# A change to a kernel

A Trainium2 kernel in raw Bass. Each change is traced through the code before it is run; then its result is given, and at the end why.

## The inputs

From the reference program:

~~~python
D_MODEL = 1024
BATCH = 1
SEQ = 512
DEPTH = 1
DEC_BATCH = 8
DEC_SEQ = 8
PAST_LEN = 2048
PAGE_SIZE = 128
MIX_W = D_MODEL
ATT_W = MIX_W // 2
SGU_W = MIX_W - ATT_W
N_ATT_HEADS = 8
D_V = ATT_W // N_ATT_HEADS
D_QK = D_V // 2
N_SGU_GROUPS = 8
SGU_GC = SGU_W // N_SGU_GROUPS
CHUNK = 128
IN_W = 3 * ATT_W + 2 * SGU_W
N_EXPERT_GROUPS = 4
EXPERTS_PER_GROUP = 4
N_EXPERTS = N_EXPERT_GROUPS * EXPERTS_PER_GROUP
TOP_K_IN_GROUP = 2
D_EXPERT = D_MODEL // 2
Q_BLOCK = 128
KV_PAGES_PER_STEP = 8
EPS = 1e-6
kernel_name = "hymba_diffattn_sgu_hmoe_step"
F32 = jnp.float32
_drawn_inputs = setup_inputs
def setup_inputs(seed: int = 0) -> dict:
    key = jax.random.key(seed)
    ks = iter(jax.random.split(key, 48))
    def nrm(shape, scale):
        return jax.random.normal(next(ks), shape, F32) * scale
    n_pages = PAST_LEN // PAGE_SIZE
    n_pool = (5 * DEC_BATCH * n_pages) // 4
    page_table = jax.random.permutation(next(ks), n_pool)[:DEC_BATCH * n_pages].reshape(DEC_BATCH, n_pages).astype(jnp.int32)
    L = DEPTH
    return {
        "x_prompt": nrm((BATCH, SEQ, D_MODEL), 1.0),
        "x_sample": nrm((DEC_BATCH, DEC_SEQ, D_MODEL), 1.0),
        "cache_k": nrm((L, n_pool, PAGE_SIZE, N_ATT_HEADS, 2 * D_QK), 1.0),
        "cache_v": nrm((L, n_pool, PAGE_SIZE, N_ATT_HEADS, D_V), 1.0),
        "page_table": page_table,
        "c_prompt": nrm((BATCH, D_MODEL), 1.0),
        "c_sample": nrm((DEC_BATCH, D_MODEL), 1.0),
        "w_ada": nrm((L, D_MODEL, 6 * D_MODEL), 0.5 * D_MODEL ** -0.5),
        "b_ada": nrm((L, 6 * D_MODEL), 0.02),
        "g_pre_mix": 1.0 + nrm((L, D_MODEL), 0.05),
        "g_post_mix": 1.0 + nrm((L, D_MODEL), 0.05),
        "g_pre_ffn": 1.0 + nrm((L, D_MODEL), 0.05),
        "g_post_ffn": 1.0 + nrm((L, D_MODEL), 0.05),
        "w_in": nrm((L, D_MODEL, IN_W), D_MODEL ** -0.5),
        "lam_q1": nrm((L, D_QK), 0.1),
        "lam_k1": nrm((L, D_QK), 0.1),
        "lam_q2": nrm((L, D_QK), 0.1),
        "lam_k2": nrm((L, D_QK), 0.1),
        "g_subln": 1.0 + nrm((L, D_V), 0.05),
        "sgu_ln_g": 1.0 + nrm((L, SGU_W), 0.05),
        "sgu_ln_b": nrm((L, SGU_W), 0.02),
        "sgu_ws": nrm((L, N_SGU_GROUPS, CHUNK, CHUNK), CHUNK ** -0.5),
        "sgu_bs": 1.0 + nrm((L, N_SGU_GROUPS, CHUNK), 0.02),
        "w_out": nrm((L, MIX_W, D_MODEL), MIX_W ** -0.5),
        "w_rg": nrm((L, D_MODEL, N_EXPERT_GROUPS), D_MODEL ** -0.5),
        "b_rg": nrm((L, N_EXPERT_GROUPS), 0.01),
        "w_re": nrm((L, D_MODEL, N_EXPERTS), D_MODEL ** -0.5),
        "b_re": nrm((L, N_EXPERTS), 0.01),
        "w_gate": nrm((L, N_EXPERTS, D_MODEL, D_EXPERT), D_MODEL ** -0.5),
        "w_up": nrm((L, N_EXPERTS, D_MODEL, D_EXPERT), D_MODEL ** -0.5),
        "w_down": nrm((L, N_EXPERTS, D_EXPERT, D_MODEL), D_EXPERT ** -0.5),
    }
def setup_inputs(seed=0):
    import zlib
    import numpy as np
    out = dict(_drawn_inputs(seed))
    spreads = {}
    factors = {'g_post_ffn': 4.085,
     'lam_q1': 3.72,
     'lam_k1': 4.334,
     'lam_q2': 3.919,
     'lam_k2': 3.804,
     'sgu_bs': 4.377,
     'b_re': 7.126}
    for name, (base, spread) in spreads.items():
        noise = np.random.default_rng([zlib.crc32(name.encode()), seed]).standard_normal(out[name].shape)
        drawn = base * np.exp(spread * noise) if base else spread * noise
        out[name] = __import__('jax').numpy.asarray(drawn.astype(out[name].dtype))
    for name, factor in factors.items():
        out[name] = (out[name] * factor).astype(out[name].dtype)
    return out
~~~

## The kernel

This version passes the check below. Parts that the changes do not touch are left out, as marked.

~~~python
import math
from contextlib import ExitStack
import numpy as np
import concourse.bass as bass
from concourse import mybir
ALU = mybir.AluOpType
ACT = mybir.ActivationFunctionType
F32 = mybir.dt.float32
I32 = mybir.dt.int32
AX = mybir.AxisListType.X
P = 128
D = 1024
KC = D // P
SEQ = 512
SB, ST, NS = 8, 8, 64
TOK = SEQ + NS
NT = 5
# ... lines 18 to 26 left out
BIG = 1e37
UNIT = 4096
MAIN = NE
FIXED = 2
WIDE = 7
HALF = P // 2
# ... lines 33 to 38 stand in the diff
    return e < FIXED or e % 2 == 0
def rows(t):
    return P if t < 4 else NS
def constant_table():
# ... lines 43 to 62 left out
    row = (p // 16) * ST + t
# ... lines 64 to 74 left out
    at, parts = {}, []
# ... lines 76 to 78 left out
        at[name] = (n, a.shape[1])
# ... lines 80 to 86 left out
class Layout:
    RING, X, HT, MP = 0, 6 * UNIT, 6 * UNIT + 5120, 6 * UNIT + 9728
    QKT, V, MIX, CST = MP + 4096, MP + 8704, MP + 11264, MP + 16384
    def __init__(self, sb, ps, where, ncst):
        self.sb, self.ps, self.where = sb, ps, where
        self.small = self.CST + ncst
        self.ring = [sb[:, s * UNIT:(s + 1) * UNIT] for s in range(6)]
# ... lines 94 to 97 left out
        self.mix = self.at(self.MIX, NT * D).rearrange("p (t n) -> p t n", t=NT)
        self.n_small = 0
    def at(self, off, n, p0=0, p1=P):
        return self.sb[p0:p1, off:off + n]
    def cst(self, name, p1=P):
        off, n = self.where[name]
        return self.at(self.CST + off, n, 0, p1)
    def take(self, n):
        off = self.small + self.n_small
        self.n_small += n
        return off
def chain(eng, sem, start=0):
    count = [start]
    def link(ins):
        count[0] += 1
        ins.then_inc(sem, 1)
        eng.wait_ge(sem, count[0])
    link.count = count
# ... lines 116 to 131 left out
class Program:
    def __init__(self, nc, a, o, where, ncst, ctx):
        self.passing = []
        self.nc, self.a, self.o, self.ctx, self.ncst = nc, a, o, ctx, ncst
        sb = ctx.enter_context(nc.sbuf_tensor("sb", [P, Layout.CST + ncst + 528], F32))
        self.PS = ctx.enter_context(nc.psum_tensor("ps", [P, 8, 512], F32))
        self.L = Layout(sb, self.PS, where, ncst)
        L = self.L
# ... lines 140 to 151 left out
        self.mod = nc.dram_tensor("mod_rows", (NS + 1, 6 * D), F32).ap()
        self.h2 = nc.dram_tensor("h2_rows", (TOK, D), F32).ap()
# ... lines 154 to 167 left out
        self.weights = self.lam[:, 100:110].rearrange("p (t j) -> p t j", t=NT)
        self.x1 = L.at(L.X, NT * D).rearrange("p (t n) -> p t n", t=NT)
    def sem(self, name):
        self.passing.append(self.nc.alloc_semaphore(name=name))
        return self.passing[-1]
# ... lines 173 to 180 left out
    def condition(self, block):
        nc, a, L, PS = self.nc, self.a, self.L, self.PS
        c_in, g_in, ws_in, bs_in = (self.sem(n) for n in ("c_in", "g_in", "ws_in", "bs_in"))
        x_ins = [self.sem(f"x_in{t}") for t in range(NT)]
        silu_c, mod_in, mod_in_s = self.sem("silu_c"), self.sem("mod_in"), self.sem("mod_in_s")
        ssq_done, rstd_done, h_done, tr_done, ev_a, ev_d = (self.sem(n) for n in
                                                            ("ssq_done", "rstd_done", "h_done", "tr_done",
                                                             "evac_act", "evac_dve"))
        dchain, pchain = self.sem("dve_chain_a"), self.sem("pool_chain_a")
        self.ev_a, self.ev_d, self.tr_done, self.h_done = ev_a, ev_d, tr_done, h_done
# ... lines 191 to 348 left out
        bank = 7
# ... lines 350 to 377 left out
        nc, a, o, L, PS = self.nc, self.a, self.o, self.L, self.PS
        grp_done, evac_done, post_done, post_ev = (self.sem(n) for n in ("grp_done", "evac_done", "post_done",
                                                                         "post_evac"))
        bn_done, rs_done, vs_ready, u_done, k_out, v_out, vs_out, ln_in = (
            self.sem(n) for n in ("bn_done", "rs_done", "vs_ready", "u_done", "k_out", "v_out", "vs_out", "ln_in"))
        dchain, pchain = self.sem("dve_chain_b"), self.sem("pool_chain_b")
        lam_in, lam_sum, lam_exp = (self.sem(n) for n in ("lam_in", "lam_sum", "lam_exp"))
        self.grp_done, self.evac_done, self.post_ev, self.posts = grp_done, evac_done, post_ev, 3 * NT
        summed = self.sem("summed")
        half = L.mix[0:NS, 3, 0:512]
# ... lines 388 to 432 left out
                pool.tensor_tensor(self.stats[0:n, 11:12], self.stats[0:n, 10:11], L.cst("half", n)[:, 0:1],
                                   ALU.pow).then_inc(rs_done, 1)
# ... lines 435 to 614 left out
        pool.tensor_tensor(ss[0:r], ss[0:r], self.L.cst("half", r)[:, 0:n], ALU.pow).then_inc(done, 1)
    def attend_prompt(self, block):
        nc, a, L, PS = self.nc, self.a, self.L, self.PS
# ... lines 618 to 620 left out
        dchain, pchain, zeroed = self.sem("dve_chain_c"), self.sem("pool_chain_c"), self.sem("c_zeroed")
        n0 = L.X
        pb = [[L.at(n0 + 4096 + 1024 * i + 512 * j, 512) for j in range(2)] for i in range(3)]
        at = [L.at(n0 + 7168 + 512 * i, 512).rearrange("p (b q) -> p b q", b=4) for i in range(2)]
# ... lines 625 to 760 left out
    def attend_sample(self):
        nc, a, L, PS = self.nc, self.a, self.L, self.PS
# ... lines 763 to 767 left out
        dchain, own_st, rs_done, o_own = (self.sem("d_" + n) for n in ("setup", "own_st", "reciprocal", "o_own"))
        n0 = L.X
        past = L.at(n0, PAST)
        S = [L.at(n0 + 2048 + 2112 * i, 2112) for i in range(2)]
        kt = [L.at(n0 + 6272 + 2048 * i, 2048).rearrange("p (h n) -> p h n", h=HP) for i in range(2)]
        at = L.at(n0 + 10368, 17 * NS).rearrange("p (g n) -> p g n", g=17)
# ... lines 774 to 777 left out
        base = L.at(n0 + 12224, NS)
# ... lines 779 to 782 left out
        with nc.Block() as block:
# ... lines 784 to 827 left out
            def _(act):
# ... lines 829 to 837 left out
                def step(b, par, keys, vals):
# ... lines 839 to 856 left out
                    if keys:
                        act.wait_ge(m_ready, b + 1)
                        act.activation(S[par], S[par], ACT.Exp, bias=nm[:, par:par + 1],
                                       accum_out=sums[:, par:par + 1]).then_inc(exp_done, 1)
                looped(act, step)
            @block.vector
            def _(dve):
# ... lines 864 to 881 left out
                def bias_max(b, ch, par):
# ... lines 883 to 885 left out
                    dve.tensor_tensor_reduce(out=S[par][:, 512 * ch:512 * ch + n],
# ... lines 887 to 889 left out
                                             accum_out=mx[:, ch:ch + 1]).then_inc(s_read, 1)
# ... lines 891 to 945 left out
            def _(pe):
# ... lines 947 to 959 left out
                def scores(b, ch, par):
                    bank = PS[:, 4 + (par + ch) % 2, :]
# ... lines 962 to 971 left out
                def weights(f, part, par):
# ... lines 973 to 1038 left out
    def merge(self, block):
        nc, a, L, PS = self.nc, self.a, self.L, self.PS
# ... lines 1041 to 1047 left out
        x_in = [self.sem(f"e_x_in{t}") for t in range(NT)]
        mod_in_s = self.sem("e_mod_in_samples")
        self.table_done, self.order_done = table_done, self.sem("e_order")
        h2_ev2 = self.sem("e_h2_ev_dve")
# ... lines 1052 to 1060 stand in the diff
        st = self.stats
        ss8, ss1, ss2 = st[:, 16:24], self.ssq, self.rstd
        x_of = [a["x_prompt"][0, t * P:(t + 1) * P, :] for t in range(4)] + \
# ... lines 1064 to 1070 stand in the diff
            room[k] += n
            assert room[k] <= 512
            return v
        t4 = lambda x: x.rearrange("p (t n) -> p t n", t=NT)
        eg, ee = t4(take("eg", 20)), t4(take("ee", 20))
        og, o1, o2 = (t4(take(n, 20)) for n in ("og", "o1", "o2"))
        gm, gs, rk = take("gm", 5), take("gs", 5), take("rk", 5)
        m12 = take("m12", 10).rearrange("p (t j) -> p t j", t=NT)
        ws = take("ws", 5)
        hot_all = take("hot", 256)
        hot = hot_all[:, 0:240].rearrange("p (j t e) -> p j t e", j=3, t=NT)
        both = hot_all[:, 160:256]
        prod = take("prod", 80).rearrange("p (t e) -> p t e", t=NT)
        over, ovpre, delta = take("over", 16), take("ovpre", 16), take("delta", 16)
        ovall = take("ovall", 256)
# ... lines 1086 to 1105 stand in the diff
            for i in range(NT):
                sp.wait_ge(x_in[i], 16)
# ... lines 1108 to 1142 stand in the diff
            act.dma_start(g_post, a["g_post_mix"].partition_broadcast(P)).then_inc(mod_in, 16)
            act.dma_start(mod[0], row_of(2)).then_inc(mod_in, 16)
            act.dma_start(self.x1[:, 0, :], x_of[0]).then_inc(x_in[0], 16)
            act.dma_start(g_pre, a["g_pre_ffn"].partition_broadcast(P)).then_inc(mod_in, 16)
            act.dma_start(mod[1], row_of(4)).then_inc(mod_in, 16)
            act.dma_start(mod[2], row_of(3)).then_inc(mod_in, 16)
            for t in range(1, NT):
                act.dma_start(self.x1[0:rows(t), t, :], x_of[t]).then_inc(x_in[t], 16)
            for b in range(SB):
                act.dma_start(osb[ST * b:ST * b + ST].rearrange("t (h d) -> t h d", h=H),
# ... lines 1153 to 1206 stand in the diff
                dve.tensor_tensor(mod[i][0:n], mod[i][0:n], g_post[0:n], ALU.mult)
                link(dve.scalar_tensor_tensor(mod[i + 1][0:n], mod[i + 1][0:n], 1.0, g_pre[0:n], ALU.add, ALU.mult))
            dve.wait_ge(self.table_in, 64)
            link(dve.memset(self.logits, 0.0))
# ... lines 1211 to 1248 stand in the diff
            def bc(x, k):
                return x.unsqueeze(2).to_broadcast([P, NT, k])
            def first_max(dst, vals, top):
                link(dve.tensor_tensor(dst, vals, bc(top, 4), ALU.is_equal))
                link(dve.tensor_tensor(dst, dst, L.cst("desc").unsqueeze(1).to_broadcast([P, NT, 4]), ALU.mult))
                link(dve.tensor_reduce(rk, dst, AX, ALU.max))
# ... lines 1255 to 1285 stand in the diff
            link(dve.tensor_tensor(oa, key.unsqueeze(1).to_broadcast([P, NE, NE]),
                                   key.unsqueeze(2).to_broadcast([P, NE, NE]), ALU.is_gt))
            link(dve.tensor_reduce(key, oa, AX, ALU.add))
            link(dve.tensor_scalar(narrow, key, FIXED + WIDE - 0.5, None, ALU.is_ge))
            dve.scalar_tensor_tensor(place, narrow, float(P * (2 - FIXED - 2 * WIDE + 1)), L.cst("place0"),
                                     ALU.mult, ALU.add).then_inc(dchain, 1)
            link.count[0] += 1
            link(dve.tensor_scalar(narrow, narrow, float(HALF), None, ALU.mult))
            dve.scalar_tensor_tensor(place, key, 2.0 * P, place, ALU.mult, ALU.add).then_inc(dchain, 1)
# ... lines 1295 to 1300 left out
            link(dve.tensor_tensor(oa, over.unsqueeze(1).to_broadcast([P, NE, NE]),
                                   L.cst("earlier").rearrange("p (e f) -> p e f", e=NE), ALU.mult))
            link(dve.tensor_reduce(ovpre, oa, AX, ALU.add))
# ... lines 1304 to 1310 stand in the diff
            link(dve.tensor_tensor(prod, rank, prod, ALU.add))
            link(dve.tensor_tensor(prod, prod, place.unsqueeze(1).to_broadcast([P, NT, NE]), ALU.add))
            link(dve.tensor_tensor(hot[:, 0:2], hot[:, 0:2], prod.unsqueeze(1).to_broadcast([P, 2, NT, NE]), ALU.mult))
# ... lines 1314 to 1321 left out
            dve.tensor_tensor(R, row.unsqueeze(2).to_broadcast([P, 10, P]),
                              L.cst("row").unsqueeze(1).to_broadcast([P, 10, P]), ALU.is_equal).then_inc(picks_done, 1)
            C4 = C.rearrange("p (t j) c -> p t j c", j=2)
            dve.tensor_tensor(C4, C4, L.cst("token").unsqueeze(2).unsqueeze(3).to_broadcast([P, NT, 2, NTILE]),
                              ALU.mult).then_inc(dchain, 1)
# ... lines 1327 to 1334 stand in the diff
            link(dve.tensor_tensor(oa, oa, L.cst("row")[:, 0:NE].unsqueeze(1).to_broadcast([P, NE, NE]), ALU.mult))
            link(dve.tensor_reduce(key, oa, AX, ALU.add))
            dve.tensor_copy(self.ints[:, 80:80 + NE], key).then_inc(self.order_done, 1)
# ... lines 1338 to 1341 left out
            link(dve.tensor_reduce(eid[:, 0:OVER], ob, AX, ALU.add))
            link(dve.tensor_scalar_min(eid[:, 0:OVER], eid[:, 0:OVER], float(NE - 1)))
            link(dve.tensor_copy(eid[:, OVER:OVER + 1], ovpre[:, NE - 1:NE]))
# ... lines 1345 to 1409 stand in the diff
            pe.matmul(PS[:, 7, RK:RK + 96], L.cst("before"), both, start=True, stop=False)
            for d in range(1, NT + 1):
# ... lines 1412 to 1423 stand in the diff
        out = {}
        for name, size in (("xg", D), ("xT", D), ("sg", DE), ("h", DE), ("hT", DE), ("y", D)):
# ... lines 1426 to 1435 stand in the diff
        B = self.expert_buffers()
        full0 = [16 * (STATIC_USES[s] + (s in W_OUT)) for s in range(6)]
        def tile_of(name, par, k, n):
            return B[name][par][:, 0:k * n].rearrange("p (k t) -> p k t", k=k)
        def bank(b, n):
            return PS[:, b, 0:4 * n].rearrange("p (k t) -> p k t", k=4)
# ... lines 1442 to 1450 left out
        def _(sp):
            def store(e, par, n):
                sp.wait_ge(y_a, e + 1)
                sp.wait_ge(y_d, e + 1)
# ... lines 1455 to 1472 left out
        def _(pool):
            def gather(e, par, n):
                if differs(e, 0) and differs(e, 1):
# ... lines 1476 to 1489 stand in the diff
            looped(pool, step)
        @block.scalar
        def _(act):
            def evac_x(e, par, n):
                act.wait_ge(x_tr, e + 1)
                act.activation(tile_of("xT", par, KC, n)[:, 0:4, :], bank(2, n), ACT.Copy).then_inc(xt_a, 1)
            evac_x(0, 0, P)
            def step(e, par, here, ahead, n, before, after):
                if here:
                    act.wait_ge(g_done, e + 1)
                    if differs(e, 0) and differs(e, 1):
                        act.wait_ge(h_done, e - 1)
                    act.activation(B["sg"][par][0:n], PS[P - n:P, 0, :], ACT.Silu).then_inc(sg_done, 1)
                if ahead:
                    evac_x(e + 1, 1 - par, after)
                if differs(e, 0):
                    act.wait_ge(d_done, e)
                    if differs(e, 1) and differs(e, 2):
                        act.wait_ge(y_out[1 - par], 8 * (e - 1 - (1 - par)))
                    act.activation(B["y"][1 - par][0:before, 0:512], PS[0:before, 5, :], ACT.Copy).then_inc(y_a, 1)
                if here:
                    act.wait_ge(h_tr, e + 1)
                    act.activation(tile_of("hT", par, FC, n), bank(4, n), ACT.Copy).then_inc(ht_ev, 1)
# ... lines 1513 to 1522 stand in the diff
                    dve.wait_ge(u_done, e + 1)
                    if differs(e, 0) and differs(e, 1):
# ... lines 1525 to 1531 stand in the diff
                        dve.wait_ge(y_out[1 - par], 8 * (e - 1 - (1 - par)))
                    dve.tensor_copy(B["y"][1 - par][0:before, 512:1024], PS[P - before:P, 6, :]).then_inc(y_d, 1)
            looped(dve, step)
# ... lines 1535 to 1550 stand in the diff
            def gate_up(e, par, n):
                pe.wait_ge(xt_a, e + 1)
                pe.wait_ge(xt_d, e + 1)
                if differs(e, 0):
                    pe.wait_ge(h_done, e)
                x = tile_of("xT", par, KC, n)
                w_gate = weights(EXPERT[par][0], e, par, KC)
                if n == P:
# ... lines 1559 to 1564 stand in the diff
                        last = pe.matmul(PS[n:P, 0, :], x[:, k, :], w_gate[:, k, :], start=k == 0, stop=k == KC - 1)
                        if k == KC - 1:
                            last.then_inc(g_done, 1)
                    last = pe.matmul(PS[0:n, 1, :], x[:, k, :], w_up[:, k, :], start=k == 0, stop=k == KC - 1)
                last.then_inc(u_done, 1)
            def down(e, par, n):
                pe.wait_ge(ht_ev, e + 1)
                if differs(e, 0):
                    pe.wait_ge(y_a, e)
                    pe.wait_ge(y_d, e)
# ... lines 1575 to 1586 left out
                last.then_inc(d_done, 1)
            def step(e, par, here, ahead, n, before, after):
# ... lines 1589 to 1594 left out
                if here:
                    pe.wait_ge(h_done, e + 1)
                    if differs(e, 0):
                        pe.wait_ge(ht_ev, e)
                    if n < P:
                        self.stand_apart(pe)
                    for k in range(FC):
# ... lines 1602 to 1608 stand in the diff
        (ix, xg_in, x_tr, xt, gate, silu, h_done, h_tr, ht, down, y_ready, y_out, up) = (
            self.sem("g_" + n) for n in ("index", "xg_in", "x_tr", "xt", "gate", "silu", "h", "h_tr", "ht", "down",
                                         "y_ready", "y_out", "up"))
        B = self.expert_buffers()
        k3 = lambda x, k: x.rearrange("p (k t) -> p k t", k=k)
        xg, xT, sg, h, hT, y = (B[n][0] for n in ("xg", "xT", "sg", "h", "hT", "y"))
# ... lines 1615 to 1634 left out
        def _(pool):
            def tile(j):
# ... lines 1637 to 1640 left out
                pool.indirect_dma_start(xg, None, self.h2,
                                        bass.IndirectOffsetOnAxis(ap=index, axis=0)).then_inc(xg_in, 16)
            looped(pool, tile)
        @block.scalar
        def _(act):
            def tile(j):
                act.wait_ge(x_tr, j + 1)
                act.activation(xT[:, 0:512], PS[:, 2, :], ACT.Copy).then_inc(xt, 1)
                act.wait_ge(gate, j + 1)
                act.activation(sg, PS[:, 0, :], ACT.Silu).then_inc(silu, 1)
# ... lines 1651 to 1693 left out
    def combine(self, block):
        nc, a, o, L = self.nc, self.a, self.o, self.L
        y_in = [self.sem(f"h_y_in{t}") for t in range(NT)]
        sq, rs, out_done, stored = (self.sem("h_" + n) for n in ("sq", "rs", "out", "stored"))
        dchain, pchain, y_done = self.sem("dve_chain_h"), self.sem("pool_chain_h"), self.sem("h_y")
        yb = [[L.at(D * (2 * t + j), D) for j in range(2)] for t in range(NT)]
        ga, g, scaled = self.ga[0:2], self.ga[2], self.sem("h_scaled")
# ... lines 1701 to 1713 left out
        def _(act):
# ... lines 1715 to 1719 left out
            for t in range(NT):
# ... lines 1721 to 1724 left out
                act.activation(yb[t][1][0:n], yb[t][0][0:n], ACT.Square,
                               accum_out=self.rstd[0:n, t:t + 1]).then_inc(sq, 1)
# ... lines 1727 to 1759 left out
def build(nc, a, o):
    where, table, _ = constant_table()
# ... lines 1762 to 1775 left out
def kernel(**inputs):
# ... lines 1777 to 1779 left out
    _, table, past = constant_table()
# ... lines 1781 to 1788 left out
~~~

## The check

Each version is built for the chip and then run in the instruction-level simulator with its race detector on. The run must end, and the outputs must be finite and agree with the reference within bounds. A version can fail by a data race, a semaphore race, a deadlock, NaN or inf, wrong values, a read of memory that it has not written, or a refusal by the build. The simulator fills memory that was never written with NaN and refuses most reads of bytes that still belong to an earlier tile. The race detector takes semaphore waits and drains, with what follows from them, as order. Queue order serves between TensorE's matmuls and transposes, except in the row-tile case below; on another engine it does not order a compute instruction's write after an earlier compute instruction's read, whatever the distance. It also counts as data races, when nothing orders them, two engines on one PSUM bank and 32-partition quadrant, reads included; two matmuls from different row tiles of one tiling mode into one bank and quadrant; and two Pool instructions in which different Q7 cores both read or both write the same 16 partitions, the cores being counted from each operand's start partition. A wait on an engine's compute instruction covers its earlier compute instructions. Most reads of SBUF or PSUM bytes last written under another tensor's name are refused, padding included.

## Change 1, to the kernel above

~~~diff
--- before.py
+++ after.py
@@ -33,6 +33,7 @@
 OVER = 10
 NTILE = MAIN + OVER
 COLS = (0, 64)
+ORDER = (0, 1, 2, 4, 3)
 def differs(b, value):
     return not isinstance(b, int) or b != value
 def wide(e):
@@ -1052,9 +1053,9 @@
         h2_out2 = self.h2_outs = [h2_out, self.sem("e_h2_out1")]
         dchain, pchain = self.sem("dve_chain_e"), self.sem("pool_chain_e")
         mod = [L.at(L.MP + D * i, D) for i in range(6)]
-        g_post, g_pre = L.at(L.QKT + 2048, D), L.at(L.QKT + 3072, D)
+        g_post, g_pre = L.at(L.QKT + 1536, D), L.at(L.QKT + 2560, D)
         sq = L.at(L.QKT + 4096, 512, 0, NS)
-        hv = [L.at(L.V + D * i, D) for i in range(2)]
+        hv = [L.mix[:, t, :] for t in range(NT)]
         osb = L.at(L.V + 2048, 512, 0, NS)
         mixT = [L.at(L.HT + D * i, D).rearrange("p (k t) -> p k t", k=KC) for i in range(2)]
         h2T = [L.at(L.HT + 2048 + D * i, D).rearrange("p (k t) -> p k t", k=KC) for i in range(2)]
@@ -1064,7 +1065,7 @@
             [a["x_sample"].rearrange("b t n -> (b t) n")]
         r0 = L.QKT + 4096
         buf = {}
-        def take(name, n, base=[r0, L.HT + 4096]):
+        def take(name, n, base=[r0, L.V + 2048]):
             room = buf.setdefault("", [0, 0])
             k = 0 if room[0] + n <= 512 else 1
             v = L.at(base[k] + room[k], n)
@@ -1086,20 +1087,24 @@
         key, narrow, place, filled = (take(n, NE) for n in ("key", "narrow", "place", "filled"))
         slotf = take("slotf", 10).rearrange("p (t j) -> p t j", t=NT)
         eid = take("eid", OVER + 1)
-        G = L.at(L.MIX, 10 * (NTILE + 1)).rearrange("p (n c) -> p n c", n=10)
-        C = L.at(L.MIX + 272, 10 * NTILE).rearrange("p (n c) -> p n c", n=10)
-        row, below = L.at(L.MIX + 536, 10), L.at(L.MIX + 548, 10)
-        R = L.at(L.MIX + 640, 10 * P).rearrange("p (n r) -> p n r", n=10)
+        G = L.at(L.V, 10 * (NTILE + 1)).rearrange("p (n c) -> p n c", n=10)
+        C = L.at(L.V + 272, 10 * NTILE).rearrange("p (n c) -> p n c", n=10)
+        row, below = L.at(L.V + 536, 10), L.at(L.V + 548, 10)
+        R = L.at(L.V + 640, 10 * P).rearrange("p (n r) -> p n r", n=10)
+        self.first_row = L.at(L.HT, NT * P).rearrange("p (t c) -> p t c", t=NT)
+        self.first_done = self.sem("e_first")
         self.ga_in = self.sem("e_ga_in")
-        self.ga = [L.at(L.MIX + 2 * D + D * i, D) for i in range(3)]
+        self.ga = [L.at(L.QKT + 512 + D * i, D) for i in range(3)]
         halves, summed = self.sem("e_halves"), self.sem("e_summed")
-        half = L.mix[0:NS, 3, 0:512]
+        half = L.at(L.V, 512, 0, NS)
         RK = 128
-        table_made = self.sem("e_table_made")
-        def proj_bank(t, c):
-            return 3 if c == 1 - t % 2 else (4 if c else 2)
-        def proj(t, n):
-            return PS[0:n, 2 + t % 2:4 + t % 2, :].rearrange("p b n -> p (b n)")
+        self.x_tr, self.xt_d = self.sem("f_x_tr"), self.sem("f_xt_d")
+        self.picks_done, self.table_made = picks_done, self.sem("e_table_made")
+        self.R, self.C = R, C
+        def proj_bank(i, c):
+            return 3 if c == 1 - i % 2 else (4 if c else 2)
+        def proj(i, n):
+            return PS[0:n, 2 + i % 2:4 + i % 2, :].rearrange("p b n -> p (b n)")
         @block.sync
         def _(sp):
             sp.wait_ge(mod_in, 16 * 5)
@@ -1108,35 +1113,35 @@
             for kind in range(3):
                 self.load_expert(sp, 0, 0, kind)
             self.load_expert(sp, 1, 1, 0)
-            sp.wait_ge(halves, 2)
+            sp.wait_ge(proj_done, 4)
             self.load_expert(sp, 1, 1, 1)
             self.load_expert(sp, 1, 1, 2)
         @block.gpsimd
         def _(pool):
             link = chain(pool, pchain)
-            for t in range(NT):
+            for i, t in enumerate(ORDER):
                 n = rows(t)
                 for s, ready, done in ((ss1, sq1, rs1), (ss2, sq2, rs2)):
-                    pool.wait_ge(ready, t + 1)
+                    pool.wait_ge(ready, i + 1)
                     self.power(pool, link, s[:, t:t + 1], 1, n, 1.0 / D, done)
-                if t == 1:
+                if i == 1:
                     pool.wait_ge(ss_ready, 1)
                     self.power(pool, link, ss8, H, NS, 1.0 / DV, ss_power)
         @block.scalar
         def _(act):
-            def evac_mix(t):
-                n = rows(t)
-                act.wait_ge(tr_done, t + 1)
-                if t >= 2:
-                    act.wait_ge(proj_done, t - 1)
-                act.activation(mixT[t % 2][:, 0:4, 0:n],
+            def evac_mix(i):
+                n = rows(ORDER[i])
+                act.wait_ge(tr_done, i + 1)
+                if i >= 2:
+                    act.wait_ge(proj_done, i - 1)
+                act.activation(mixT[i % 2][:, 0:4, 0:n],
                                PS[:, 0, :].rearrange("p (k t) -> p k t", k=4)[:, :, 0:n], ACT.Copy).then_inc(ev_a, 1)
-            def evac_h2(t):
-                m = rows(t)
-                act.wait_ge(h2_tr, t + 1)
-                if t >= 2:
-                    act.wait_ge(log_done, t - 1)
-                act.activation(h2T[t % 2][:, 0:4, 0:m],
+            def evac_h2(i):
+                m = rows(ORDER[i])
+                act.wait_ge(h2_tr, i + 1)
+                if i >= 2:
+                    act.wait_ge(log_done, i - 1)
+                act.activation(h2T[i % 2][:, 0:4, 0:m],
                                PS[:, 5, :].rearrange("p (k t) -> p k t", k=4)[:, :, 0:m], ACT.Copy).then_inc(h2_ev, 1)
             evac_mix(0)
             row_of = lambda c: self.mod[NS, c * D:(c + 1) * D].partition_broadcast(P)
@@ -1153,54 +1158,52 @@
                               self.o_sample[b].rearrange("(h t) d -> t h d", h=H)).then_inc(o_in, 16)
             for i, c in enumerate((2, 4, 3)):
                 act.dma_start(mod[3 + i][0:NS], self.mod[0:NS, c * D:(c + 1) * D]).then_inc(mod_in_s, 16)
-            for t in range(NT):
+            for i, t in enumerate(ORDER):
                 n = rows(t)
                 if t < 4:
-                    act.wait_ge(proj_done, t + 1)
+                    act.wait_ge(proj_done, sum(u < 4 for u in ORDER[:i + 1]))
                 else:
                     act.wait_ge(summed, 2)
-                if t >= 2:
-                    act.wait_ge(h2_tr, t - 1)
-                    act.wait_ge(h2_out2[t % 2], 16 * (t // 2))
-                act.activation(hv[t % 2][0:n], proj(t, n), ACT.Square, accum_out=ss1[0:n, t:t + 1]).then_inc(sq1, 1)
-                if t >= 1:
-                    evac_h2(t - 1)
-                if t + 1 < NT:
-                    evac_mix(t + 1)
-                act.wait_ge(x1_done, t + 1)
-                act.activation(hv[t % 2][0:n], self.x1[0:n, t, :], ACT.Square,
+                act.activation(hv[t][0:n], proj(i, n), ACT.Square, accum_out=ss1[0:n, t:t + 1]).then_inc(sq1, 1)
+                if i >= 1:
+                    evac_h2(i - 1)
+                if i + 1 < NT:
+                    evac_mix(i + 1)
+                act.wait_ge(x1_done, i + 1)
+                act.activation(hv[t][0:n], self.x1[0:n, t, :], ACT.Square,
                                accum_out=ss2[0:n, t:t + 1]).then_inc(sq2, 1)
-                act.wait_ge(h2_done, t + 1)
-                act.dma_start(self.h2[P * t:P * t + n, :], hv[t % 2][0:n]).then_inc(h2_out2[t % 2], 16)
+                act.wait_ge(h2_done, i + 1)
+                act.dma_start(self.h2[P * t:P * t + n, :], hv[t][0:n]).then_inc(h2_out2[i % 2], 16)
             evac_h2(NT - 1)
             act.wait_ge(exp_in, 1)
             act.activation(eg, eg, ACT.Exp).then_inc(exp_out, 1)
             act.wait_ge(exp_in, 2)
-            act.activation(ee, ee, ACT.Exp).then_inc(exp_out, 1)
-            act.wait_ge(tr_done, NT)
+            act.activation(m12, m12, ACT.Exp).then_inc(exp_out, 1)
+            act.wait_ge(mod_in, 16 * 5)
             act.dma_start(self.ga[0], self.mod[NS, 5 * D:6 * D].partition_broadcast(P)).then_inc(self.ga_in, 16)
             act.dma_start(self.ga[1][0:NS], self.mod[0:NS, 5 * D:6 * D]).then_inc(self.ga_in, 16)
             act.dma_start(self.ga[2], self.a["g_post_ffn"].partition_broadcast(P)).then_inc(self.ga_in, 16)
         @block.vector
         def _(dve):
             link = chain(dve, dchain)
-            def evac_mix(t):
+            def evac_mix(i):
+                n = rows(ORDER[i])
+                dve.wait_ge(tr_done, i + 1)
+                if i >= 2:
+                    dve.wait_ge(proj_done, i - 1)
+                dve.tensor_copy(mixT[i % 2][:, 4:8, 0:n],
+                                PS[:, 1, :].rearrange("p (k t) -> p k t", k=4)[:, :, 0:n]).then_inc(ev_d, 1)
+            def evac_h2(i):
+                n = rows(ORDER[i])
+                dve.wait_ge(h2_tr, i + 1)
+                if i >= 2:
+                    dve.wait_ge(log_done, i - 1)
+                dve.tensor_copy(h2T[i % 2][:, 4:8, 0:n],
+                                PS[:, 6, :].rearrange("p (k t) -> p k t", k=4)[:, :, 0:n]).then_inc(h2_ev2, 1)
+            def read_logits(i):
+                t = ORDER[i]
                 n = rows(t)
-                dve.wait_ge(tr_done, t + 1)
-                if t >= 2:
-                    dve.wait_ge(proj_done, t - 1)
-                dve.tensor_copy(mixT[t % 2][:, 4:8, 0:n],
-                                PS[:, 1, :].rearrange("p (k t) -> p k t", k=4)[:, :, 0:n]).then_inc(ev_d, 1)
-            def evac_h2(t):
-                n = rows(t)
-                dve.wait_ge(h2_tr, t + 1)
-                if t >= 2:
-                    dve.wait_ge(log_done, t - 1)
-                dve.tensor_copy(h2T[t % 2][:, 4:8, 0:n],
-                                PS[:, 6, :].rearrange("p (k t) -> p k t", k=4)[:, :, 0:n]).then_inc(h2_ev2, 1)
-            def read_logits(t):
-                n = rows(t)
-                dve.wait_ge(log_done, t + 1)
+                dve.wait_ge(log_done, i + 1)
                 dve.tensor_tensor(self.logits[0:n, t, :], PS[0:n, 7, 20 * t:20 * t + 20], self.b_r[0:n], ALU.add
                                   ).then_inc(log_read, 1)
             def modulation(i, n):
@@ -1211,38 +1214,40 @@
             evac_mix(0)
             dve.wait_ge(mod_in, 16 * 5)
             modulation(0, P)
-            for t in range(NT):
+            for i, t in enumerate(ORDER):
                 n = rows(t)
-                i = 0 if t < 4 else 3
+                m = 0 if t < 4 else 3
                 x1 = self.x1[0:n, t, :]
-                h = hv[t % 2][0:n]
+                h = hv[t][0:n]
                 if t == 4:
                     for c in range(2):
-                        bank = proj_bank(t, c)
+                        bank = proj_bank(i, c)
                         dve.wait_ge(halves, c + 1)
                         link(dve.tensor_copy(half, PS[NS:P, bank, :]))
                         dve.tensor_tensor(PS[0:NS, bank, :], PS[0:NS, bank, :], half, ALU.add).then_inc(summed, 1)
                         dve.wait_ge(summed, c + 1)
-                if t >= 1:
-                    evac_h2(t - 1)
-                if t + 1 < NT:
-                    evac_mix(t + 1)
-                dve.wait_ge(rs1, t + 1)
+                if i >= 1:
+                    evac_h2(i - 1)
+                if i + 1 < NT:
+                    evac_mix(i + 1)
+                dve.wait_ge(rs1, i + 1)
                 dve.wait_ge(x_in[t], 16)
-                link(dve.scalar_tensor_tensor(h, proj(t, n), ss1[0:n, t:t + 1], mod[i][0:n], ALU.mult, ALU.mult))
+                link(dve.scalar_tensor_tensor(h, proj(i, n), ss1[0:n, t:t + 1], mod[m][0:n], ALU.mult, ALU.mult))
                 dve.tensor_tensor(x1, x1, h, ALU.add).then_inc(x1_done, 1)
-                if t >= 1:
-                    read_logits(t - 1)
-                dve.wait_ge(rs2, t + 1)
-                dve.wait_ge(x1_done, t + 1)
-                link(dve.scalar_tensor_tensor(h, x1, ss2[0:n, t:t + 1], mod[i + 1][0:n], ALU.mult, ALU.mult))
-                dve.tensor_tensor(h, h, mod[i + 2][0:n], ALU.add).then_inc(h2_done, 1)
-                if t == 1:
+                if i >= 1:
+                    read_logits(i - 1)
+                dve.wait_ge(rs2, i + 1)
+                dve.wait_ge(x1_done, i + 1)
+                link(dve.scalar_tensor_tensor(h, x1, ss2[0:n, t:t + 1], mod[m + 1][0:n], ALU.mult, ALU.mult))
+                dve.tensor_tensor(h, h, mod[m + 2][0:n], ALU.add).then_inc(h2_done, 1)
+                if i == 1:
                     dve.wait_ge(o_in, 16 * SB)
                     self.head_norm(dve, link, osb, sq, ss8, L.mix[0:NS, 4, 0:512], NS, ss_ready, ss_power, 1
                                    ).then_inc(mix_ready, 1)
                     dve.wait_ge(mod_in_s, 16 * 3)
                     modulation(3, NS)
+                if i == 3:
+                    link(dve.memset(both[:, 80:96], 0.0))
             evac_h2(NT - 1)
             read_logits(NT - 1)
             dve.wait_ge(log_read, NT)
@@ -1255,31 +1260,36 @@
                 link(dve.tensor_tensor(dst, dst, bc(rk, 4), ALU.is_equal))
             lg, le = self.logits[:, :, 0:4], self.logits[:, :, 4:20]
             link(dve.tensor_reduce(gm, lg, AX, ALU.max))
-            dve.tensor_tensor(eg, lg, bc(gm, 4), ALU.subtract).then_inc(exp_in, 1)
             first_max(og, lg, gm)
+            link(dve.memset(og[NS:P, 4, :], 0.0))
             by_group = lambda x: x.rearrange("p t (g j) -> p t g j", g=4)
             ogb = og.unsqueeze(3).to_broadcast([P, NT, 4, 4])
             link(dve.tensor_tensor(by_group(prod), by_group(le), ogb, ALU.mult))
             link(dve.tensor_reduce(ee, prod.rearrange("p t (g j) -> p t j g", g=4), AX, ALU.add))
-            link(dve.tensor_reduce(gs, ee, AX, ALU.max))
-            dve.tensor_tensor(ee, ee, bc(gs, 4), ALU.subtract).then_inc(exp_in, 1)
-            dve.wait_ge(exp_out, 2)
             link(dve.tensor_reduce(m12[:, :, 0], ee, AX, ALU.max))
             first_max(o1, ee, m12[:, :, 0])
-            link(dve.scalar_tensor_tensor(ee, o1, -2.0, ee, ALU.mult, ALU.add))
+            link(dve.scalar_tensor_tensor(ee, o1, -BIG, ee, ALU.mult, ALU.add))
             link(dve.tensor_reduce(m12[:, :, 1], ee, AX, ALU.max))
             first_max(o2, ee, m12[:, :, 1])
+            for j, oj in ((0, o1), (1, o2)):
+                link(dve.tensor_tensor(by_group(hot[:, j]), ogb, oj.unsqueeze(2).to_broadcast([P, NT, 4, 4]), ALU.mult))
+            dve.tensor_tensor(hot[:, 2], hot[:, 0], hot[:, 1], ALU.add).then_inc(hot_done, 1)
+            dve.tensor_tensor(eg, lg, bc(gm, 4), ALU.subtract).then_inc(exp_in, 1)
+            link(dve.tensor_tensor(m12[:, :, 1], m12[:, :, 1], m12[:, :, 0], ALU.subtract))
+            dve.memset(m12[:, :, 0], 0.0).then_inc(exp_in, 1)
+            dve.wait_ge(exp_out, 2)
+            link(dve.tensor_reduce(gs, eg, AX, ALU.add))
             link(dve.tensor_tensor(ws, m12[:, :, 0], m12[:, :, 1], ALU.add))
-            link(dve.tensor_reduce(gs, eg, AX, ALU.add))
             link(dve.tensor_tensor(ws, ws, gs, ALU.mult))
             link(dve.reciprocal(ws, ws))
-            link(dve.tensor_tensor(self.weights, m12, bc(ws, 2), ALU.mult))
-            link(dve.memset(both[:, 80:96], 0.0))
-            for j, oj in ((0, o1), (1, o2)):
-                link(dve.tensor_tensor(by_group(hot[:, j]), ogb, oj.unsqueeze(2).to_broadcast([P, NT, 4, 4]), ALU.mult))
-                link(dve.memset(hot[NS:P, j, 4, :], 0.0))
-            dve.tensor_tensor(hot[:, 2], hot[:, 0], hot[:, 1], ALU.add).then_inc(hot_done, 1)
+            dve.tensor_tensor(self.weights, m12, bc(ws, 2), ALU.mult).then_inc(dchain, 1)
+            link.count[0] += 1
             dve.wait_ge(rank_done, 1)
+            rank = PS[:, 7, RK:RK + 80].rearrange("p (t e) -> p t e", t=NT)
+            link(dve.scalar_tensor_tensor(rk.unsqueeze(2), rank[:, :, 0:1], 1.0, hot[:, 2, :, 0:1], ALU.add, ALU.mult))
+            dve.scalar_tensor_tensor(self.first_row, L.cst("row").unsqueeze(1).to_broadcast([P, NT, P]), 1.0,
+                                     rk.unsqueeze(2).to_broadcast([P, NT, P]), ALU.add, ALU.is_equal
+                                     ).then_inc(self.first_done, 1)
             total = PS[:, 7, RK + 80:RK + 96]
             oa = ovall.rearrange("p (e f) -> p e f", e=NE)
             link(dve.scalar_tensor_tensor(key, total, float(NE), L.cst("tie"), ALU.mult, ALU.add))
@@ -1304,7 +1314,6 @@
             link(dve.tensor_scalar(delta, ovpre, float(P), float(P * (MAIN - 1)), ALU.mult, ALU.add))
             link(dve.tensor_tensor(delta, delta, narrow, ALU.add))
             link(dve.tensor_tensor(delta, delta, place, ALU.subtract))
-            rank = PS[:, 7, RK:RK + 80].rearrange("p (t e) -> p t e", t=NT)
             link(dve.tensor_tensor(prod, rank, narrow.unsqueeze(1).to_broadcast([P, NT, NE]), ALU.add))
             link(dve.tensor_scalar(prod, prod, float(P), None, ALU.is_ge))
             link(dve.tensor_tensor(prod, prod, delta.unsqueeze(1).to_broadcast([P, NT, NE]), ALU.mult))
@@ -1327,8 +1336,9 @@
             link.count[0] += 1
             dve.wait_ge(dchain, link.count[0])
             dve.memset(C[NS:P, 8:10, :], 0.0).then_inc(picks_done, 1)
+            self.expert_evac_x(dve, 0, 0, P)
             dve.tensor_copy(self.ints[:, 32:42], sl)
-            dve.wait_ge(table_made, 1)
+            dve.wait_ge(self.table_made, 1)
             dve.tensor_copy(self.ints[:, 0:NTILE], PS[:, 6, 0:NTILE]).then_inc(table_done, 1)
             link(dve.tensor_tensor(oa, place.unsqueeze(1).to_broadcast([P, NE, NE]),
                                    L.cst("mainbase").unsqueeze(2).to_broadcast([P, NE, NE]), ALU.is_equal))
@@ -1345,65 +1355,68 @@
             link(dve.tensor_copy(self.ints[:, 48:49 + OVER], eid))
         @block.tensor
         def _(pe):
-            def mix_tr(t):
+            def mix_tr(i):
+                t = ORDER[i]
                 n = rows(t)
-                if t >= 1:
-                    pe.wait_ge(ev_a, t)
-                    pe.wait_ge(ev_d, t)
+                if i >= 1:
+                    pe.wait_ge(ev_a, i)
+                    pe.wait_ge(ev_d, i)
                 if t == 4:
                     pe.wait_ge(mix_ready, 1)
                 for k in range(KC):
                     last = pe.transpose(PS[:, k // 4, (k % 4) * P:(k % 4) * P + n], L.mix[0:n, t, k::KC],
                                         L.cst("ident", n)[:, 0:n])
                 last.then_inc(tr_done, 1)
-            def h2_tr_of(t):
+            def h2_tr_of(i):
+                t = ORDER[i]
                 n = rows(t)
-                pe.wait_ge(h2_done, t + 1)
-                if t >= 1:
-                    pe.wait_ge(h2_ev, t)
-                    pe.wait_ge(h2_ev2, t)
+                pe.wait_ge(h2_done, i + 1)
+                if i >= 1:
+                    pe.wait_ge(h2_ev, i)
+                    pe.wait_ge(h2_ev2, i)
                 for k in range(KC):
-                    last = pe.transpose(PS[:, 5 + k // 4, (k % 4) * P:(k % 4) * P + n], hv[t % 2][0:n, k::KC],
+                    last = pe.transpose(PS[:, 5 + k // 4, (k % 4) * P:(k % 4) * P + n], hv[t][0:n, k::KC],
                                         L.cst("ident", n)[:, 0:n])
                 last.then_inc(h2_tr, 1)
-            def logits_of(t):
+            def logits_of(i):
+                t = ORDER[i]
                 n = rows(t)
-                pe.wait_ge(h2_ev, t + 1)
-                pe.wait_ge(h2_ev2, t + 1)
+                pe.wait_ge(h2_ev, i + 1)
+                pe.wait_ge(h2_ev2, i + 1)
                 for c in COLS[:-(-n // 64)]:
                     for k in range(KC):
-                        last = pe.matmul(PS[c:c + 64, 7, 20 * t:20 * t + 20], h2T[t % 2][:, k, c:c + 64],
+                        last = pe.matmul(PS[c:c + 64, 7, 20 * t:20 * t + 20], h2T[i % 2][:, k, c:c + 64],
                                          self.w_r[:, k, :], start=k == 0, stop=k == KC - 1)
                 last.then_inc(log_done, 1)
             mix_tr(0)
-            for t in range(NT):
+            for i, t in enumerate(ORDER):
                 n = rows(t)
-                pe.wait_ge(ev_a, t + 1)
-                pe.wait_ge(ev_d, t + 1)
-                for i, c in enumerate((t % 2, 1 - t % 2)):
-                    if t == 0:
+                pe.wait_ge(ev_a, i + 1)
+                pe.wait_ge(ev_d, i + 1)
+                for f, c in enumerate((i % 2, 1 - i % 2)):
+                    if i == 0:
                         pe.wait_ge(self.ring_full[W_OUT[c]], 16 * STATIC_USES[W_OUT[c]] + 16)
-                    if t >= 2 - i:
-                        pe.wait_ge(x1_done, t - 1 + i)
+                    if i >= 2 - f:
+                        pe.wait_ge(x1_done, i - 1 + f)
                     w = L.ring[W_OUT[c]].rearrange("p (k n) -> p k n", k=KC)
                     if t < 4:
                         for k in range(KC):
-                            last = pe.matmul(PS[:, proj_bank(t, c), :], mixT[t % 2][:, k, :], w[:, k, :],
+                            last = pe.matmul(PS[:, proj_bank(i, c), :], mixT[i % 2][:, k, :], w[:, k, :],
                                              start=k == 0, stop=k == KC - 1)
                     else:
                         for k in range(KC // 2):
                             for c0, kk in ((0, k), (NS, k + KC // 2)):
-                                last = pe.matmul(PS[c0:c0 + NS, proj_bank(t, c), :], mixT[t % 2][:, kk, 0:NS],
+                                last = pe.matmul(PS[c0:c0 + NS, proj_bank(i, c), :], mixT[i % 2][:, kk, 0:NS],
                                                  w[:, kk, :], start=k == 0, stop=k == KC // 2 - 1)
                         last.then_inc(halves, 1)
                 if t < 4:
                     last.then_inc(proj_done, 1)
-                if t >= 1:
-                    h2_tr_of(t - 1)
-                if t + 1 < NT:
-                    mix_tr(t + 1)
-                if t >= 1:
-                    logits_of(t - 1)
+                if i >= 1:
+                    h2_tr_of(i - 1)
+                if i + 1 < NT:
+                    mix_tr(i + 1)
+                if i >= 1:
+                    logits_of(i - 1)
             h2_tr_of(NT - 1)
             logits_of(NT - 1)
             pe.wait_ge(hot_done, 1)
@@ -1412,12 +1425,6 @@
                 last = pe.matmul(PS[:, 7, RK + 16 * d:RK + 96], L.cst("ones"), both[:, 0:96 - 16 * d], start=False,
                                  stop=d == NT)
             last.then_inc(rank_done, 1)
-            pe.wait_ge(picks_done, 2)
-            for c in COLS:
-                for n in range(2 * NT):
-                    last = pe.matmul(PS[c:c + 64, 6, 0:NTILE], R[:, n, c:c + 64], C[:, n, :], start=n == 0,
-                                     stop=n == 2 * NT - 1)
-            last.then_inc(table_made, 1)
     def expert_buffers(self):
         L = self.L
         n = L.HT
@@ -1426,10 +1433,15 @@
             out[name] = [L.at(n + size * i, size) for i in range(2)]
             n += 2 * size
         return out
+    def expert_evac_x(self, dve, e, par, n):
+        x = self.expert_buffers()["xT"][par][:, 0:KC * n].rearrange("p (k t) -> p k t", k=KC)
+        dve.wait_ge(self.x_tr, e + 1)
+        dve.tensor_copy(x[:, 4:8, :], self.PS[:, 3, 0:4 * n].rearrange("p (k t) -> p k t", k=4)).then_inc(self.xt_d, 1)
     def experts(self, block):
         nc, L, PS = self.nc, self.L, self.PS
-        (x_tr, xt_a, xt_d, g_done, u_done, sg_done, h_done, h_tr, ht_ev, d_done, y_a, y_d, ix_done) = (
-            self.sem("f_" + n) for n in ("x_tr", "xt_a", "xt_d", "gate", "up", "silu", "h", "h_tr", "ht_ev", "down",
+        x_tr, xt_d = self.x_tr, self.xt_d
+        (xt_a, g_done, u_done, sg_done, h_done, h_tr, ht_ev, d_done, y_a, y_d, ix_done) = (
+            self.sem("f_" + n) for n in ("xt_a", "gate", "up", "silu", "h", "h_tr", "ht_ev", "down",
                                          "y_a", "y_d", "index"))
         xg_in = [self.sem("f_xg_in0"), self.sem("f_xg_in1")]
         y_out = [self.sem("f_y_out0"), self.sem("f_y_out1")]
@@ -1476,14 +1488,13 @@
                     pool.wait_ge(x_tr, e - 1)
                 index = self.ints[:, 60 + par:61 + par]
                 pool.tensor_copy(index, self.ints[:, bass.ds(e, 1)]).then_inc(ix_done, 1)
-                pool.wait_ge(ix_done, e + 1)
+                pool.wait_ge(ix_done, e)
                 self.stand_apart(pool)
                 pool.indirect_dma_start(B["xg"][par][0:n], None, self.h2,
                                         bass.IndirectOffsetOnAxis(ap=index[0:n], axis=0)).then_inc(xg_in[par], 16)
             pool.wait_ge(self.table_done, 1)
             pool.wait_ge(self.h2_outs[0], 48)
             pool.wait_ge(self.h2_outs[1], 32)
-            gather(0, 0, P)
             def step(e, par, here, ahead, n, before, after):
                 if ahead:
                     gather(e + 1, 1 - par, after)
@@ -1513,10 +1524,6 @@
             looped(act, step)
         @block.vector
         def _(dve):
-            def evac_x(e, par, n):
-                dve.wait_ge(x_tr, e + 1)
-                dve.tensor_copy(tile_of("xT", par, KC, n)[:, 4:8, :], bank(3, n)).then_inc(xt_d, 1)
-            evac_x(0, 0, P)
             def step(e, par, here, ahead, n, before, after):
                 if here:
                     dve.wait_ge(sg_done, e + 1)
@@ -1525,7 +1532,7 @@
                         dve.wait_ge(h_tr, e - 1)
                     dve.tensor_tensor(B["h"][par][0:n], B["sg"][par][0:n], PS[0:n, 1, :], ALU.mult).then_inc(h_done, 1)
                 if ahead:
-                    evac_x(e + 1, 1 - par, after)
+                    self.expert_evac_x(dve, e + 1, 1 - par, after)
                 if differs(e, 0):
                     dve.wait_ge(d_done, e)
                     if differs(e, 1) and differs(e, 2):
@@ -1535,16 +1542,30 @@
         @block.tensor
         def _(pe):
             def tokens(e, par, n):
-                pe.wait_ge(xg_in[par], 16 + 8 * (e - par))
-                if differs(e, 0):
-                    pe.wait_ge(xt_a, e)
-                    pe.wait_ge(xt_d, e)
+                pe.wait_ge(xg_in[par], 8 * (e + par))
+                pe.wait_ge(xt_a, e)
+                pe.wait_ge(xt_d, e)
                 if n < P:
                     self.stand_apart(pe)
                 for k in range(KC):
                     last = pe.transpose(PS[:, 2 + k // 4, (k % 4) * n:(k % 4 + 1) * n], B["xg"][par][0:n, k::KC],
                                         L.cst("ident", n)[:, 0:n])
                 last.then_inc(x_tr, 1)
+            def first_tokens():
+                pe.wait_ge(self.first_done, 1)
+                for k in range(KC):
+                    for t in range(NT):
+                        n = rows(t)
+                        last = pe.matmul(PS[:, 2 + k // 4, (k % 4) * P:(k % 4 + 1) * P], L.mix[0:n, t, k::KC],
+                                         self.first_row[0:n, t, :], start=t == 0, stop=t == NT - 1)
+                last.then_inc(x_tr, 1)
+            def table():
+                pe.wait_ge(self.picks_done, 2)
+                for c in COLS:
+                    for n in range(2 * NT):
+                        last = pe.matmul(PS[c:c + 64, 6, 0:NTILE], self.R[:, n, c:c + 64], self.C[:, n, :],
+                                         start=n == 0, stop=n == 2 * NT - 1)
+                last.then_inc(self.table_made, 1)
             def weights(slot, e, par, k):
                 pe.wait_ge(self.ring_full[slot], full0[slot] + 16 + 8 * (e - par))
                 return L.ring[slot].rearrange("p (k n) -> p k n", k=k)
@@ -1559,6 +1580,8 @@
                     for k in range(KC):
                         last = pe.matmul(PS[:, 0, :], x[:, k, :], w_gate[:, k, :], start=k == 0, stop=k == KC - 1)
                     last.then_inc(g_done, 1)
+                if not differs(e, 0):
+                    table()
                 w_up = weights(EXPERT[par][1], e, par, KC)
                 for k in range(KC):
                     if n < P:
@@ -1602,7 +1625,7 @@
                         last = pe.transpose(PS[:, 4, n * k:n * k + n], B["h"][par][0:n, k::FC],
                                             L.cst("ident", n)[:, 0:n])
                     last.then_inc(h_tr, 1)
-            tokens(0, 0, P)
+            first_tokens()
             looped(pe, step)
     def later_tiles(self, block):
         nc, L, PS = self.nc, self.L, self.PS
~~~

### Trace

1. Hunks in order.
- `ORDER = (0, 1, 2, 4, 3)` is added.
- `g_post` and `g_pre` move to QKT+1536 and QKT+2560. `hv` becomes the five `L.mix[:, t, :]` rows.
- The second `take` base moves from HT+4096 to V+2048.
- `G`, `C`, `row`, `below`, `R` move from MIX to V. `first_row` (HT, 640 words) and `first_done` are new. `ga` moves to QKT+512. `half` moves to V. `x_tr`, `xt_d`, `picks_done`, `table_made` become shared.
- The sync wait changes from `halves` 2 to `proj_done` 4.
- Pool, ACT, DVE and PE loops are indexed by position `i`, with `t = ORDER[i]`. The `hv` reuse waits go. `ga` loads wait on `mod_in`, 80.
- The `both` tail memset moves to i == 3. The DVE routing is reordered. `first_row` is built from PSUM bank 7.
- Expert 0's x evacuation moves into merge's DVE code. The table matmuls (bank 6) move into `gate_up`.
- Gather 0 is replaced by `first_tokens` (banks 2 and 3). The `ix_done` and `xg_in` thresholds change.

2. Word addresses relative to MP: QKT = 4096, V = 8704, MIX = 11264, CST = 16384. HT is MP-4608. The unchanged line `mod = [L.at(L.MP + D * i, D) for i in range(6)]` gives mod[4] = [4096, 5120) and mod[5] = [5120, 6144). In QKT terms mod[5] is [QKT+1024, QKT+2048).

3. New `g_post` at QKT+1536 is [5632, 6656) from MP. New `g_pre` is [6656, 7680). Before the change `g_post` began at QKT+2048 = 6144, exactly where mod[5] ends. Now [5632, 6144), which is 512 words, belongs to both `g_post` and mod[5]. Does the partition range separate them? `act.dma_start(g_post, a["g_post_mix"].partition_broadcast(P))` writes all 128 partitions. `act.dma_start(mod[3 + i][0:NS], ...)` at i = 2 writes mod[5] on partitions 0 to 63. They share 64 partitions by 512 words.

4. Does anything order those accesses? On ACT's queue, the `g_post` load is followed by the other `mod_in` loads, the x loads, the `o_sample` loads and then the three `mod_in_s` loads. All these lines are printed, with no `wait_ge` between the `g_post` load and the mod[5] load. The Trainium skill, DMA page, says that two DMAs through the same engine or queue are not ordered in their writes, and that only the full completion count is. The two writes are therefore unordered.

5. Readers of the shared bytes: DVE does `dve.wait_ge(mod_in, 16 * 5)` and then `modulation(0, P)`, which reads `g_post[0:n]` with n = 128. The mod[5] load signals `mod_in_s`, which DVE first waits for at i == 1, `dve.wait_ge(mod_in_s, 16 * 3)`. The first modulation read thus also runs unordered with the mod[5] write. Then `modulation(3, NS)` reads `g_post[0:64]`, whose first 512 columns hold either gain or shift data. If mod[5] landed last, mod[3] is scaled by shift values. If `g_post` landed last, `mod[m + 2]` for samples has its second half replaced by gains. Both orders damage the sample rows. The conflict depends on no left-out line.

6. Other moved memory. `ga` is QKT+512 to QKT+3584, over mod[4], mod[5], `g_post` and `g_pre`. Its loads follow `act.wait_ge(exp_in, 2)`, incremented after the last DVE use of those, so it closes. Expert buffers use 2*(1024+1024+512+512+512+1024) = 9216 words from HT, ending at MP+4608 = QKT+512, exactly where `ga` begins.

7. `take`: 20*5+15+10+5+256+80+16+16 = 498 words in the first base, and `delta` overflows to V+2048. The first base aliases `sq`, used by `head_norm` at i == 1, and the early memset of `both` is at i == 3. The second base aliases `osb`, finished in the same `head_norm`. `R` ends at V+1920, below V+2048. `head_norm`'s internal links are left out.

8. `hv` in `mix`: at position i, ACT writes row t after `proj_done` (or `summed` for t = 4), and those matmuls waited on `ev_a` and `ev_d`, which waited on the transposes that read row t. Row 4 is written by `head_norm` at i = 1, transposed during trip 2 after `mix_ready`, and overwritten at i = 3. The counts are: positions 0, 1, 2 need `proj_done` 1, 2, 3, position 4 needs 4, and position 3 uses `summed` 2. `evac_mix(4)` waits `proj_done` 3, satisfied by positions 0 to 2, which covers position 2's use of mixT[0]. Closed.

9. h2 stores: positions 0, 2, 4 go to `h2_outs[0]`, 48, and positions 1, 3 to `h2_outs[1]`, 32. The Pool waits match.

10. Expert counts: gather(1) makes `ix_done` 1, wait e = 1. `tokens(1, 1)` waits xg_in[1] at 8*2 = 16, and `tokens(2, 0)` waits xg_in[0] at 16, its first gather. Both are right without gather 0.

11. Possible cycle: DVE waits `x_tr` 1 inside merge, PE supplies it in `first_tokens` after `first_done`, then `table()` needs `picks_done` 2, which DVE incremented before waiting. PE's `gate_up(0)` needs `xt_a`, and ACT reaches its `evac_x(0, 0, P)` after `exp_in` 2. There is no cycle if the merge and experts bodies share a block; that line is left out.

12. `first_row`: (rank+1)*hot compared with row+1 gives zero matches for unpicked tokens. `og[NS:P, 4, :]` is zeroed before it is used, so padded tokens are excluded. `first_tokens` reads rows 0 to n of each mix tile, all written by DVE before. The `first_done` wait follows all PE uses of h2T and mixT. Operands are in SBUF with legal starts.

13. Weighing: the overlap of `g_post` with mod[5] is present on every schedule, early in merge. It is a write against a write by two DMAs, and a DVE read against a DMA write, with no semaphore between. Wrong sample values would follow as well, but the detector meets the race first. The forecast is a data race on words QKT+1536 to QKT+2048, partitions 0 to 63.

Verdict before the run: it fails with a data race (chance of passing: 4 in 100).

### Result

The version failed with a data race.

~~~text
RaceCondition: Single-core race (core 0)
WRITE(sb) without proper synchronization with prior op WRITE(sb) that updates e_mod_in to 16, but this WRITE only waited on e_mod_in >= 0 since its last clear or decrement (16 increments before that are not counted). Both are SDMA packets (numbered per (queue, engine) ring, over the whole run, in the order their producers registered them): prior is packets on HWDGE queue of Activation (qActDynamicHW) engines 0,1,2,3,4,5,6,7,8,9,10,11,12,13,14,15 (#36 on engine 0); current is packets on HWDGE queue of Activation (qActDynamicHW) engines 0,1,2,3,4,5,6,7,8,9,10,11,12,13,14,15 (#56 on engine 0): th [cut]
Prior Instruction I-4729 : ACT DMACopy out=[dt.float32@sb_set+39936:[[53085, 128], [1, 1024]]] in=[dt.float32@in_g_post_mix_set:[[0, 128], [1, 1024]]] queue=qActDynamicHW mode=Copy oob_is_err=True cce_op=AluOpType.bypass single_packet=False ant_dge_precooked=True  update:S[e_mod_in]+=16
Current Instruction I-4749 : ACT DMACopy out=[dt.float32@sb_set+39424:[[53085, 64], [1, 1024]]] in=[dt.float32@mod_rows_set+3072:[[6144, 64], [1, 1024]]] queue=qActDynamicHW mode=Copy oob_is_err=True cce_op=AluOpType.bypass single_packet=False ant_dge_precooked=False  update:S[e_mod_in_samples]+=16
~~~

## Trying a fix

Step 3 found it: 39936 is QKT+1536 (`g_post`, #36), and 39424 is `mod[5]` (#56), overlapping by 512 words. `g_post` and `g_pre` must start at mod[5]'s end. Separately, at `i` = 3 PE fills c = 1 first while DVE awaits c = 0: DVE must follow PE's order.

~~~diff
--- before.py
+++ after.py
@@ -1054,5 +1054,5 @@
         dchain, pchain = self.sem("dve_chain_e"), self.sem("pool_chain_e")
         mod = [L.at(L.MP + D * i, D) for i in range(6)]
-        g_post, g_pre = L.at(L.QKT + 1536, D), L.at(L.QKT + 2560, D)
+        g_post, g_pre = L.at(L.QKT + 2048, D), L.at(L.QKT + 3072, D)
         sq = L.at(L.QKT + 4096, 512, 0, NS)
         hv = [L.mix[:, t, :] for t in range(NT)]
@@ -1221,10 +1221,10 @@
                 h = hv[t][0:n]
                 if t == 4:
-                    for c in range(2):
+                    for f, c in enumerate((i % 2, 1 - i % 2)):
                         bank = proj_bank(i, c)
-                        dve.wait_ge(halves, c + 1)
+                        dve.wait_ge(halves, f + 1)
                         link(dve.tensor_copy(half, PS[NS:P, bank, :]))
                         dve.tensor_tensor(PS[0:NS, bank, :], PS[0:NS, bank, :], half, ALU.add).then_inc(summed, 1)
-                        dve.wait_ge(summed, c + 1)
+                        dve.wait_ge(summed, f + 1)
                 if i >= 1:
                     evac_h2(i - 1)
~~~

The gains now fill QKT+2048 to QKT+4096, between mod[5] and `sq`; `ga` overlaps them only after `exp_in` 2. With DVE following PE's order, `halves` 1 covers bank 4 and `halves` 2 bank 3, and `summed` still counts 1, 2. No space or count is added. The remaining risk is another fault hidden behind the early race, in the moved table or the left-out lines that share V, MIX or `first_row`. Chance of passing: 82 in 100.

The patched version passed the check.

The run confirms that the patched version passes; it was not run on a chip. The patch cures both faults and adds no wait; it gives up only the move of `g_post` and `g_pre`. "`g_post` and `g_pre` must start at mod[5]'s end" is false: `g_pre` starts at `L.QKT + 3072`, and each of the two only has to stay clear of words that are live at the same time, mod[5] among them. "DVE must follow PE's order" is too strict: a wait for `halves` 2 before either bank would serve too. The bank order on DVE was not tested alone, so its need is not proven by a run.

## Why change 1 failed

The deciding rule is on the Trainium skill's DMA page: two DMAs through one queue are not ordered in their writes; the full completion count is the order. Before the change, disjoint words protected the loads. A chip is harmed too: sample gains or shifts are wrong in up to 512 columns, and the prompt gains on partitions 0 to 63 can be wrong as well, since `modulation(0, P)` reads `g_post` with no wait on the mod[5] load (not run).

For `halves`, a count of 1 covers only the bank that PE fills first, so a DVE that waits for 1 must take that bank; a count of 2 covers both. Before, `t` = 4 gave PE the order 0, 1.

The trace in hindsight. The forecast was right, and steps 3 to 5 decided it. Step 8 says rightly that "position 3 uses `summed` 2", but its "Closed" is false: it did not match each `halves` count to its bank, so it missed the bank order at `i` = 3, which the patched version corrects. Step 7 notes that the links inside `head_norm` are left out, and step 11 depends on a left-out line about the shared block. The patched version keeps both arrangements and passes, which settles those doubts for the check only.

To carry over. When scratch buffers are moved, list each one's words and partitions beside every neighbour live at that time, DMA destinations included. When a tile's position in a loop changes parity, match each semaphore count to the bank it then stands for.
